# A change to a kernel

A Trainium2 kernel in Tile for eight cores. Each change is traced through the code before it is run; then its result is given, and at the end why.

## The inputs

From the reference program:

~~~python
D_MODEL = 2048
BATCH = 1
SEQ = 256
DEPTH = 1
CTX_LEN = 256
GRID_W = 64
N_BRANCH = 4
BRANCH_W = D_MODEL // N_BRANCH
GROUP_W = 128
N_GROUPS = BRANCH_W // GROUP_W
N_IN_SLICES = 8
IN_W = N_IN_SLICES * BRANCH_W
POOL_WINDOWS = (2, 4, 8, 16)
CHUNK = 128
CONV_W = 4
LRU_C = 8.0
NA_HEADS = N_GROUPS
NA_HEAD_DIM = GROUP_W
NA_WIN_R = 8
NA_WIN_C = 16
D_FF = -(-(8 * D_MODEL) // (3 * 256)) * 256
EPS = 1e-6
NEG_INF = -1e30
kernel_name = "hybrid_pool_sgu_rglru_natten_gated_merge"
_drawn_inputs = setup_float32
def setup_float32(seed: int = 0) -> dict:
    key = jax.random.key(0)
    ks = jax.random.split(key, 32)
    f32 = jnp.float32
    D = D_MODEL
    def nrm(k, shape, std):
        return jax.random.normal(k, shape, f32) * std
    a_c = jax.random.uniform(ks[21], (DEPTH, 2, BRANCH_W), f32, 0.9, 0.999)
    a_base = a_c ** (1.0 / LRU_C)
    return {
        "x": nrm(ks[0], (BATCH, SEQ, D), 1.0),
        "c": nrm(ks[1], (BATCH, D), 1.0),
        "ctx": nrm(ks[2], (BATCH, CTX_LEN, D), 1.0),
        "c_ctx": nrm(ks[3], (D,), 1.0),
        "w_mod": nrm(ks[4], (DEPTH, D, 6 * D), 0.5 * D ** -0.5),
        "b_mod": nrm(ks[5], (DEPTH, 6 * D), 0.02),
        "g_mix": 1.0 + nrm(ks[6], (DEPTH, D), 0.02),
        "g_ffn": 1.0 + nrm(ks[7], (DEPTH, D), 0.02),
        "g_final": 1.0 + nrm(ks[8], (D,), 0.02),
        "w_in": nrm(ks[9], (DEPTH, D, IN_W), D ** -0.5),
        "w_pool": nrm(ks[10], (DEPTH, N_GROUPS, GROUP_W, GROUP_W), GROUP_W ** -0.5),
        "pool_scale": 1.0 + nrm(ks[11], (DEPTH, BRANCH_W), 0.1),
        "gmlp_ln_g": 1.0 + nrm(ks[12], (DEPTH, BRANCH_W), 0.02),
        "w_sp": nrm(ks[13], (DEPTH, N_GROUPS, CHUNK, CHUNK), CHUNK ** -0.5),
        "b_sp": 1.0 + nrm(ks[14], (DEPTH, N_GROUPS, CHUNK), 0.1),
        "conv_w": nrm(ks[15], (DEPTH, CONV_W, BRANCH_W), CONV_W ** -0.5),
        "conv_b": nrm(ks[16], (DEPTH, BRANCH_W), 0.02),
        "w_rg": nrm(ks[17], (DEPTH, 2, N_GROUPS, GROUP_W, GROUP_W), GROUP_W ** -0.5),
        "b_rg": nrm(ks[18], (DEPTH, 2, BRANCH_W), 0.1),
        "w_ig": nrm(ks[19], (DEPTH, 2, N_GROUPS, GROUP_W, GROUP_W), GROUP_W ** -0.5),
        "b_ig": nrm(ks[20], (DEPTH, 2, BRANCH_W), 0.1),
        "lru_lam": jnp.log(a_base) - jnp.log1p(-a_base),
        "rpb": nrm(ks[22], (DEPTH, NA_HEADS, 2 * NA_WIN_R - 1, 2 * NA_WIN_C - 1), 0.1),
        "w_branch": nrm(ks[23], (DEPTH, N_BRANCH, BRANCH_W, D), BRANCH_W ** -0.5),
        "w_gate": nrm(ks[24], (DEPTH, D, N_BRANCH, D), D ** -0.5),
        "w_out": nrm(ks[25], (DEPTH, D, D), D ** -0.5),
        "w_ffn_gate": nrm(ks[26], (DEPTH, D, D_FF), D ** -0.5),
        "w_ffn_up": nrm(ks[27], (DEPTH, D, D_FF), D ** -0.5),
        "w_ffn_down": nrm(ks[28], (DEPTH, D_FF, D), D_FF ** -0.5),
    }
def setup_float32(seed=0):
    import zlib
    import numpy as np
    out = dict(_drawn_inputs(seed))
    spreads = {}
    factors = {'g_mix': 5.79,
     'g_ffn': 33.597,
     'g_final': 23.021,
     'pool_scale': 14.576,
     'gmlp_ln_g': 67.16,
     'b_sp': 14.015,
     'b_rg': 23.971,
     'b_ig': 20.673,
     'rpb': 200.0,
     'conv_b': 10.387}
    for name, (base, spread) in spreads.items():
        noise = np.random.default_rng([zlib.crc32(name.encode()), seed]).standard_normal(out[name].shape)
        drawn = base * np.exp(spread * noise) if base else spread * noise
        out[name] = __import__('jax').numpy.asarray(drawn.astype(out[name].dtype))
    for name, factor in factors.items():
        out[name] = (out[name] * factor).astype(out[name].dtype)
    return out
def setup_inputs():
    return {k: jnp.asarray(v).astype(jnp.bfloat16) for k, v in setup_float32(0).items()}
~~~

## The kernel

This version passes the check below. Parts that the changes do not touch are left out, as marked.

~~~python
from contextlib import ExitStack
from concourse import mybir
import concourse.bass as bass
AF = mybir.ActivationFunctionType
OP = mybir.AluOpType
BF = mybir.dt.bfloat16
F32 = mybir.dt.float32
ET = mybir.EngineType
AX = ("core_a", "core_b", "hbm")
GX = ("core_a", "core_b")
G8 = [list(range(8))]
EPS = 1e-6
NEG = -1e30
FB = 704
def input_shard_spec():
    return {
        "ctx": (None, AX, None),
        "w_gate": (None, None, None, AX),
        "w_branch": (None, None, None, AX),
        "w_out": (None, None, AX),
        "w_ffn_gate": (None, None, AX),
        "w_ffn_up": (None, None, AX),
# ... lines 23 to 37 left out
def kernel(tc, ins, outs):
    nc = tc.nc
    V, S, PE, PL, SP = nc.vector, nc.scalar, nc.tensor, nc.gpsimd, nc.sync
    es = ExitStack()
    with es:
        p1 = es.enter_context(tc.sbuf_pool(name="p1", bufs=1, reuse_waits="tile"))
        ring = es.enter_context(tc.sbuf_pool(name="ring", bufs=6))
        psp = es.enter_context(tc.psum_pool(name="psp", bufs=8))
        keep = late = fp = p1
        def bank(dt=F32):
            return psp.tile([128, 512] if dt == F32 else [128, 1024], dt, name="ps", tag="ps")
        hx = keep.tile([128, 8, 516], BF, name="hx")
        cx = keep.tile([128, 8, 512], BF, name="cx")
        m1g = keep.tile([128, 8, 4, 2], F32, name="m1g")
        m2g = keep.tile([128, 8, 4], F32, name="m2g")
        stg = keep.tile([128, 8, 4], F32, name="stg")
        ag = [keep.tile([128, 8, 6 + h, 128], BF, name=f"ag{h}") for h in range(2)]
        rx, rc = ag[0][:, :, 0:2, :].rearrange("p r a b -> p r (a b)"), ag[1][:, :, 5:7, :].rearrange("p r a b -> p r (a b)")
        yg = ag[1][:, :, 0:5, :].rearrange("p r a b -> p r (a b)")
        mgg = [hx[:, :, h * 256:h * 256 + 256].rearrange("p r (a b) -> p r a b", a=2) for h in range(2)]
        xg = [cx[:, :, h * 256:h * 256 + 256].rearrange("p r (a b) -> p r a b", a=2) for h in range(2)]
# ... lines 59 to 62 left out
        def send(i, dst, src, a2a=False):
            pat = "R p S f -> S p R f" if a2a else "R p f -> S p R f"
            if len(dst.shape) == 4:
                dst = dst.rearrange("p r a b -> p r (a b)")
            kw = {"rearrange": pat} if a2a else {"repeat": pat}
            incs[i] = (cc.remote_dma_broadcast_einops(dst, src, remote_sem=cc.sems[i], **kw), dst)
        def wait(i):
            inc, dst = incs[i]
            cc.wait_inc(cc.sems[i], inc, acquire=[dst])
# ... lines 72 to 75 left out
        xcn = ring.tile([128, 2, 2048], BF, name="rg", tag="rg")
        xc, xn = xcn[0:64, 0, :], xcn[0:64, 1, :]
        S.dma_start(out=xcn[32:64, 0, :], in_=ins["ctx"][0])
        vr1 = keep.tile([48, 128], BF, name="vr1")
        S.dma_start(out=vr1[0:16, :], in_=rows(ins["c"][0]))
        S.dma_start(out=vr1[16:32, :], in_=rows(ins["c_ctx"][:]))
        S.dma_start(out=vr1[32:48, :], in_=rows(ins["g_mix"][0]))
        ident = keep.tile([128, 128], BF, name="ident")
        PL.memset(ident[:], 0.0)
        PL.affine_select(out=ident[:], in_=ident[:], compare_op=OP.not_equal, fill=1.0, base=0,
                         pattern=[[-1, 128]], channel_multiplier=1)
        epst = keep.tile([128, 1], F32, name="epst")
        V.memset(epst[:], EPS)
        ones = keep.tile([128, 128], BF, name="ones")
        V.memset(ones[:], 1.0)
        tab = keep.tile([128, 3, 8], F32, name="tab")
# ... lines 92 to 96 left out
        cv = keep.tile([128, 3, 1], F32, name="cv")
        V.tensor_copy(cv[:], tab[:, :, bass.ds(pv, 1)])
        hw, hh, fl = cv[:, 0, :], cv[:, 1, :], cv[:, 2, :]
        vr2 = keep.tile([26, 128], BF, name="vr2")
        vr4 = keep.tile([8, 128], BF, name="vr4")
        vr3 = keep.tile([4, 128], BF, name="vr3")
        VC1 = keep.tile([128, 48], F32, name="VC1")
        VC2 = keep.tile([128, 38], F32, name="VC2")
        tiny = keep.tile([128, 2], F32, name="tiny")
        scr = keep.tile([1, 128], BF, name="scr")
        with tc.manual_schedule(engines={ET.PE, ET.SP, ET.Pool, ET.DVE, ET.Activation}):
            nthr = [0]
            def hold(ap):
                i = nthr[0]
                nthr[0] += 1
                SP.dma_start(out=scr[0:1, i * 2:i * 2 + 2], in_=ap[0:1, 0:2])
            hist = []
            def load(out, in_, probe, depth=3):
                if len(hist) >= depth and len(hist) % 2 == 0:
                    hold(hist[-depth])
                SP.dma_start(out=out, in_=in_)
                hist.append(probe)
            wgd = ins["w_gate"][0].rearrange("(k p) n c -> p k n c", p=128)
            gw = [ring.tile([128, 16, 256], BF, name="rg", tag="rg")]
# ... lines 121 to 125 left out
            for i in range(2):
                w = ring.tile([128, 8, 512], BF, name="rg", tag="rg")
# ... lines 128 to 134 left out
            T = st(1) * 1536 + st(2) * 512 + st(4) * 1536 + st(5) * 512 - st(7) * 1024
            offP = nc.s_assert_within(T - st(3) * 1792 - st(6) * 2816 + 1536, 0, 3840, skip_runtime_bounds_check_because=why)
            offQ = nc.s_assert_within(T - st(3) * 2304 - st(6) * 1280 + 768, 0, 3840, skip_runtime_bounds_check_because=why)
            for i, a in ((0, rows(ins["g_ffn"][0])), (16, ins["conv_w"][0]), (20, ins["conv_b"][:, :]),
                         (21, ins["b_rg"][0]), (22, ins["b_ig"][0]), (23, ins["lru_lam"][0]), (24, ins["pool_scale"][:, :]),
                         (25, ins["gmlp_ln_g"][:, :])):
                PL.dma_start(out=vr2[i:i + a.shape[0], :], in_=a)
            S.activation(tiny[:, 0:1], epst[:], AF.Sqrt)
            ss = keep.tile([64, 4], F32, name="ss")
            CUT = 1152
            S.activation(xn[:, 0:CUT], xc[:, 0:CUT], AF.Square, accum_out=ss[:, 0:1])
            V.tensor_tensor_reduce(xn[:, CUT:2048], xc[:, CUT:2048], xc[:, CUT:2048], 1.0, 0.0, OP.mult, OP.add, ss[:, 1:2])
            V.tensor_tensor(ss[:, 2:3], ss[:, 0:1], ss[:, 1:2], op=OP.add)
            S.activation(ss[:, 3:4], ss[:, 2:3], AF.Sqrt, scale=1.0 / 2048, bias=epst[0:64, :])
            V.reciprocal(ss[:, 3:4], ss[:, 3:4])
            for q in range(2):
                V.tensor_scalar(xn[:, q * 1024:q * 1024 + 1024], xc[:, q * 1024:q * 1024 + 1024], ss[:, 3:4], None, op0=OP.mult)
            pst = bank(BF)
            PE.transpose(pst[:, 0:48], vr1[:, :], ident[0:48, 0:48])
            V.tensor_copy(VC1[:], pst[:, 0:48])
            th32 = p1.tile([128, 32], F32, name="th32")
            S.activation(th32[:], VC1[:, 0:32], AF.Tanh, scale=0.5)
            pb = bank(BF)
            for k in range(16):
                PE.transpose(pb[:, k * 64:k * 64 + 64], xn[:, k * 128:k * 128 + 128], ident[0:64, 0:64])
            pbv = pb[:].rearrange("p (k s t) -> p k s t", k=16, s=2)
            xs = p1.tile([128, 16, 32], BF, name="xs", tag="sel")
            cs_ = p1.tile([128, 16, 32], BF, name="cs_", tag="cs")
            V.tensor_copy(xs[:], pbv[:, :, 0, :])
            send(0, hx[:, :, 0:512], xs[:].rearrange("p a b -> p (a b)"))
            sc = keep.tile([128, 2, 16], BF, name="sc")
# ... lines 166 to 168 left out
            wf = p1.tile([128, 16, 2, FB], BF, name="wf")
            win_d = ins["w_in"][0].rearrange("(k p) c -> p k c", p=128)
            winw = wf[:].rearrange("p k u c -> p (k u c)")[:, 0:8192].rearrange("p (k c) -> p k c", k=16)
            def load_win(k0, k1):
                for c, off in ((0, offP), (256, offQ)):
                    SP.dma_start(out=winw[:, k0:k1, c:c + 256], in_=win_d[:, k0:k1, bass.ds(off, 256)])
            load_win(0, 4)
            m1 = p1.tile([128, 4, 2], F32, name="m1")
            negI = p1.tile([128, 128], BF, name="negI")
            PL.memset(negI[:], 0.0)
            for b in (-63, -191):
                PL.affine_select(out=negI[:], in_=negI[:], compare_op=OP.not_equal, fill=1.0, base=b,
                                 pattern=[[1, 128]], channel_multiplier=1)
            D = p1.tile([128, 2, 128], F32, name="D", tag="D")
            PL.iota(D[:], pattern=[[128, 2], [-1, 128]], base=0, channel_multiplier=1,
                    allow_small_or_imprecise_dtypes=True)
            tt = p1.tile([128, 128], F32, name="tt", tag="tt")
            PL.iota(tt[:], pattern=[[1, 128]], base=0, channel_multiplier=0, allow_small_or_imprecise_dtypes=True)
            zc = p1.tile([128, 2, 260], BF, name="zc", tag="zc")
            PL.memset(zc[:], 0.0)
            pm = bank()
            pv2 = bank(BF)
# ... lines 191 to 206 left out
            xo = p1.tile([128, 2, 256], BF, name="xo", tag="lsum")
            SP.dma_start(out=xo[:], in_=ins["x"][0].rearrange("(t p) d -> p t d", p=128)[:, :, bass.ds(pd * 256, 256)])
            wpool = p1.tile([128, 128], BF, name="wpool")
            wsp = p1.tile([128, 128], BF, name="wsp")
            wrg = p1.tile([128, 128], BF, name="wrg")
            wig = p1.tile([128, 128], BF, name="wig")
            bspb = p1.tile([128, 128], BF, name="bspb")
            biasT = p1.tile([128, 4, 64], BF, name="biasT")
            def load256(view):
                w = ring.tile([128, 16, 256], BF, name="rg", tag="rg")
                for q in range(2):
                    load(w[:, q * 8:q * 8 + 8, :], view[:, q * 8:q * 8 + 8, :], w[0:1, q * 8, 0:16])
                return w
# ... lines 220 to 224 left out
            hT = p1.tile([128, 16, 256], BF, name="hT", tag="hT")
            cT = p1.tile([128, 16, 256], BF, name="cT", tag="cT")
            A1 = p1.tile([128, 2, 16], F32, name="A1")
# ... lines 228 to 230 left out
            def modulate(s, ks):
                src, dst = ((hx, hT), (cx, cT))[s]
                for k in ks:
                    o_ = dst[:, k, :].rearrange("p (r t) -> p r t", r=8)
                    i_ = src[:, :, k * 32:k * 32 + 32]
                    bias = m1g[:, k // 4, k % 4, s:s + 1]
                    if k % 3 == 2 and (s == 0 or k > 8):
                        S.activation(o_, i_, AF.Identity, scale=A1[:, s, k:k + 1], bias=bias)
                    else:
                        V.tensor_scalar(o_, i_, A1[:, s, k:k + 1], bias, op0=OP.mult, op1=OP.add)
            modulate(0, range(16))
            S.copy(cs_[:], pbv[:, :, 1, :])
# ... lines 243 to 247 left out
            for rr in range(2):
                src_ = bass.AP(ins["rpb"], (pd & 1) * (-62) + (7 - rr) * 31 - 48, [[1, 64], [31, 4], [1, 64]])
                SP.dma_start(out=biasT[rr * 64:rr * 64 + 64], in_=src_)
            for o_, i_ in ((wsp, ins["w_sp"][0, 0]), (wrg, ins["w_rg"][0, 0, 0]), (wig, ins["w_ig"][0, 0, 0])):
                SP.dma_start(out=o_[:], in_=i_)
            hoff = p1.tile([128, 3], F32, name="hoff")
            V.tensor_scalar(hoff[:, 0:1], hh, 128.0, None, op0=OP.mult)
# ... lines 255 to 258 left out
            cnt = p1.tile([128, 128], F32, name="cnt", tag="cnt")
            rcn = p1.tile([128, 128], F32, name="rcn", tag="rcn")
            lo = p1.tile([128, 128], F32, name="lo", tag="lo")
# ... lines 262 to 265 left out
            bm = p1.tile([128, 2, 128], F32, name="bm", tag="bm")
            band = p1.tile([128, 2, 128], BF, name="band")
            be = p1.tile([128, 2, 128], F32, name="be", tag="be")
# ... lines 269 to 272 left out
            dg = p1.tile([128, 4, 128], BF, name="dg", tag="dg")
            for i in range(4):
                V.tensor_scalar(dg[:, i, :], ident[:], VC2[:, 24 + i:25 + i], None, op0=OP.mult)
            lk = p1.tile([128, 3], F32, name="lk")
            S.activation(lk[:, 0:1], VC2[:, 31:32], AF.Softplus, scale=-1.0)
            V.tensor_scalar(lk[:, 0:1], lk[:, 0:1], -4.0, None, op0=OP.mult)
            V.tensor_scalar(lk[:, 1:3], VC2[:, 29:31], 0.5, None, op0=OP.mult)
# ... lines 280 to 282 left out
            for k in range(16):
                for t in range(2):
                    PE.matmul(px[t][:], hT[:, k, t * 128:t * 128 + 128], winw[:, k, :], start=k == 0, stop=k == 15)
            pc = [bank(), bank()]
            sx = p1.tile([128, 2, 2, 2, 2, 128], BF, name="sx", tag="b4")
            sw = ((pa + 5) >> 3) - ((pa + 2) >> 3)
            for g2 in range(2):
                off = nc.s_assert_within(sw * 256 if g2 == 0 else sw * (-256) + 256, 0, 256,
                                         skip_runtime_bounds_check_because="sw is one bit")
                for t in range(2):
                    S.copy(sx[:, g2, :, 0, t, :], px[t][:, bass.ds(off, 256)].rearrange("p (gb c) -> p gb c", gb=2))
            sxv = sx[:].rearrange("p a b h t c -> p (a b) h (t c)")
            V.tensor_copy(sxv[:, :, 1], sxv[:, :, 0])
            send(3, rx, sx[:].rearrange("p a b h t c -> p (a b h) (t c)"), a2a=True)
            hold(sx[0:1, 1, 1, 1, 1, 0:16])
            gw.append(load256(wgd[:, :, 1, :]))
            gw.append(ring.tile([128, 16, 256], BF, name="rg", tag="rg"))
            load(gw[2][:, 0:8, :], wgd[:, 0:8, 2, :], gw[2][0:1, 0, 0:16])
            for o_, i_ in ((wpool, ins["w_pool"][0, 0]), (bspb, ins["b_sp"][0, 0].partition_broadcast(128))):
                SP.dma_start(out=o_[:], in_=i_)
            modulate(1, range(5, 16))
            for k in range(16):
                for t in range(2):
                    PE.matmul(pc[t][:, 0:256], cT[:, k, t * 128:t * 128 + 128], winw[:, k, 0:256], start=k == 0, stop=k == 15)
            st6 = p1.tile([128, 2, 6], F32, name="st6")
            mv = p1.tile([128, 2, 2], F32, name="mv")
            for t in range(2):
                V.bn_stats(st6[:, t, :], px[t][:])
                V.bn_aggr(mv[:, t, :], st6[:, t, :])
            S.activation(mv[:, :, 1], mv[:, :, 1], AF.Sqrt, bias=epst[:])
            V.reciprocal(mv[:, :, 1], mv[:, :, 1])
            send(15, stg[:], mv[:].rearrange("p a b -> p (a b)"))
            for rr in range(2):
                bt = biasT[rr * 64:rr * 64 + 64]
                PL.affine_select(out=bt[:, :, 0:48], in_=bt[:, :, 0:48], compare_op=OP.is_ge, fill=NEG,
                                 base=-55, pattern=[[0, 4], [1, 48]], channel_multiplier=1)
                PL.affine_select(out=bt[:, :, 16:64], in_=bt[:, :, 16:64], compare_op=OP.is_ge, fill=NEG,
                                 base=54, pattern=[[0, 4], [-1, 48]], channel_multiplier=-1)
            gth = keep.tile([128, 2, 4, 256], BF, name="gth")
            gstate = [0, None]
            def fill(m):
                for _ in range(m):
                    i = gstate[0]
                    if i == 128:
                        return
                    n, cb, k = i // 32, i // 16 % 2, i % 16
                    if k == 0:
                        gstate[1] = bank()
                    PE.matmul(gstate[1][:, 0:256], gw[n][:, k, cb * 128:cb * 128 + 128], hT[:, k, :], start=k == 0, stop=k == 15)
                    if k == 15:
                        S.activation(gth[:, cb, n, :], gstate[1][:, 0:256], AF.Tanh, scale=0.5)
                    gstate[0] += 1
            wait(3)
            wait(15)
            bit = lambda e: nc.s_assert_within(e, 0, 3, skip_runtime_bounds_check_because="three times one bit of pid")
            g3 = bit((pv >> 2) * 3)
            g0 = [nc.s_assert_within((pa >> 2) * (-3) + 3 + i, i, 3 + i, skip_runtime_bounds_check_because="three times one bit of pid")
                  for i in range(3)]
            half = lambda q: nc.s_assert_within((q & 1) * 128, 0, 128, skip_runtime_bounds_check_because="one bit of pid")
            hb, hs = half(pv), half(pa)
            h2 = nc.s_assert_within((pv & 1) * 2, 0, 2, skip_runtime_bounds_check_because="one bit of pid")
            sel = p1.tile([128, 3, 2, 128], BF, name="sel", tag="sel")
            hv = p1.tile([128, 3, 128], BF, name="hv")
            uq = p1.tile([128, 256], BF, name="uq", tag="uq")
            cs = p1.tile([128, 3, 2, 128], BF, name="cs", tag="cs")
            stl = p1.tile([128, 2], F32, name="stl")
            sq = p1.tile([128, 2, 2, 2, 2, 128], BF, name="sq", tag="c4")
            for t in range(2):
                S.copy(sq[:, 0, :, 0, t, :], pc[t][:, 0:256].rearrange("p (gb c) -> p gb c", gb=2))
            V.tensor_copy(sq[:, 0, :, 1].rearrange("p g t c -> p g (t c)"), sq[:, 0, :, 0].rearrange("p g t c -> p g (t c)"))
            V.tensor_copy(sq[:, 1].rearrange("p g h t c -> p (g h t c)"), sq[:, 0].rearrange("p g h t c -> p (g h t c)"))
            send(5, rc, sq[:].rearrange("p x g h t c -> p (x g h) (t c)"), a2a=True)
            V.tensor_copy(sel[:].rearrange("p k t c -> p k (t c)"), rx[:, bass.ds(g3, 3), :])
            wait(5)
            hold(sq[0:1, 1, 1, 1, 1, 0:16])
            load(gw[2][:, 8:16, :], wgd[:, 8:16, 2, :], gw[2][0:1, 8, 0:16])
            for i, a in ((0, bmod[bass.ds(pd * 4 + 48, 4), :]), (4, bmod[bass.ds(pd * 2 + 32, 2), :]), (6, bmod[bass.ds(pd * 2 + 80, 2), :])):
                SP.dma_start(out=vr4[i:i + a.shape[0], :], in_=a)
            gw.append(load256(wgd[:, :, 3, :]))
            wb = load256(ins["w_branch"][0].rearrange("n (k p) c -> p (n k) c", p=128))
            ssw = []
            for i in range(2):
                w = ring.tile([128, 8, 512], BF, name="rg", tag="rg")
                for q in range(2):
                    k0 = i * 8 + q * 4
                    load(w[:, q * 4:q * 4 + 4, :], wmod[:, k0:k0 + 4, bass.ds(pd * 512 + 6144, 512)], w[0:1, q * 4, 0:16])
                ssw.append(w)
            for i in range(2):
                S.copy(hv[:, i, :], rx[:, bass.ds(g0[2 * i], 1), bass.ds(hs, 128)].rearrange("p o c -> p (o c)"))
            S.copy(uq[:], rx[:, bass.ds(g0[1], 1), :].rearrange("p o c -> p (o c)"))
            S.activation(tiny[:, 1:2], epst[:], AF.Tanh)
            V.tensor_copy(stl[:], stg[:, 6, bass.ds(h2, 2)])
            V.tensor_scalar(hv[:, 2, :], rx[:, 6, bass.ds(hb, 128)], stl[:, 0:1], stl[:, 1:2], op0=OP.subtract, op1=OP.mult)
            kT = p1.tile([128, 512], BF, name="kT", tag="kT")
            qT = p1.tile([128, 128], BF, name="qT")
            zv = p1.tile([128, 512], BF, name="zv", tag="zv")
            wspT = p1.tile([128, 128], BF, name="wspT")
            uT = p1.tile([128, 128], BF, name="uT")
            gl = p1.tile([128, 256], BF, name="gl", tag="gl")
            glh = p1.tile([128, 2, 256], BF, name="glh")
            lg = p1.tile([128, 256], BF, name="lg", tag="lg")
            gq = p1.tile([128, 256], F32, name="gq")
            nmx = p1.tile([128, 3], F32, name="nmx")
            pr = p1.tile([128, 512], BF, name="pr", tag="pr")
            prT = p1.tile([128, 4, 128], BF, name="prT", tag="prT")
            ys = p1.tile([128, 640], BF, name="ys", tag="ys")
            sg = p1.tile([128, 128], F32, name="sg", tag="tt")
            po = p1.tile([128, 128], BF, name="po")
            lrA = p1.tile([128, 4, 512], F32, name="lrA", tag="cT")
            lrB = p1.tile([128, 4, 512], F32, name="lrB", tag="lrB")
            thr, thi, t2, aa = (lrA[:, i, :] for i in range(4))
            av, sqt, hf, hbk = (lrB[:, i, :] for i in range(4))
            X, C = slice(256, 512), slice(0, 256)
            def conv(s, w):
                for i in range(4):
                    PE.matmul(pz[:, w], dg[:, i, :], zc[:, s, i:i + 256], start=i == 0, stop=i == 3)
                S.activation(zv[:, w], pz[:, w], AF.Identity, bias=VC2[:, 28:29])
            def lru_gates(w):
                PE.matmul(pR[:, w], wrg[:], zv[:, w], start=True, stop=True)
                PE.matmul(pI[:, w], wig[:], zv[:, w], start=True, stop=True)
                S.activation(thr[:, w], pR[:, w], AF.Tanh, scale=0.5, bias=lk[:, 1:2])
                S.activation(av[:, w], thr[:, w], AF.Exp, scale=lk[:, 0:1], bias=lk[:, 0:1])
                S.activation(t2[:, w], thr[:, w], AF.Tanh, scale=lk[:, 0:1], bias=lk[:, 0:1])
                S.activation(thi[:, w], pI[:, w], AF.Tanh, scale=0.5, bias=lk[:, 2:3])
            def lru_v(w):
                V.tensor_tensor(aa[:, w], av[:, w], av[:, w], op=OP.mult)
                V.scalar_tensor_tensor(aa[:, w], aa[:, w], 1.0, t2[:, w], op0=OP.add, op1=OP.mult)
# ... lines 410 to 429 left out
            V.tensor_copy(uT[:], tX[:, 896:1024])
            V.tensor_copy(cs[:].rearrange("p k t c -> p k (t c)"), rc[:, bass.ds(g3, 3), :])
            fill(5)
            lru_gates(X)
            fill(1)
            tC = bank(BF)
            for t in range(2):
                PE.transpose(tC[:, t * 128:t * 128 + 128], cs[:, 0, t, :], ident[:])
            for t in range(2):
                PE.transpose(tC[:, 256 + t * 128:384 + t * 128], cs[:, 1, t, :], ident[:])
            V.tensor_tensor(gq[:], lg[:], lg[:], op=OP.mult)
            V.tensor_copy(zc[:, 0, 2:258], tC[:, 0:256])
# ... lines 442 to 458 left out
            S.activation(pr[:], pS[:], AF.Exp, bias=nmx[:, 0:1], accum_out=nmx[:, 1:2])
            S.activation(gq[:], gq[:], AF.Tanh, scale=0.7978845608028654)
            V.scalar_tensor_tensor(thi[:, C], thi[:, C], 1.0, zv[:, C], op0=OP.add, op1=OP.mult)
            for w in (C, X):
                S.activation(sqt[:, w], aa[:, w], AF.Sqrt, scale=-1.0)
            V.reciprocal(nmx[:, 2:3], nmx[:, 1:2])
            V.tensor_scalar(pr[:], pr[:], nmx[:, 2:3], None, op0=OP.mult)
# ... lines 466 to 475 left out
            S.copy(prT[:].rearrange("p a b -> p (a b)"), pP[:, 0:512])
            S.activation(ys[:, 256:384], pY[:, 128:256], AF.Copy, scale=VC2[:, 32:33])
            V.scalar_tensor_tensor(thi[:, C], thi[:, C], 0.5, sqt[:, C], op0=OP.mult, op1=OP.mult)
            V.tensor_tensor_scan(hbk[:, 0:256][:, ::-1], av[:, 0:256][:, ::-1], thi[:, 0:256][:, ::-1], 0.0, op0=OP.mult, op1=OP.add)
            V.scalar_tensor_tensor(thi[:, X], thi[:, X], 0.5, sqt[:, X], op0=OP.mult, op1=OP.mult)
            V.tensor_tensor_scan(hbk[:, 256:512][:, ::-1], av[:, 256:512][:, ::-1], thi[:, 256:512][:, ::-1], hbk[:, 0:1], op0=OP.mult, op1=OP.add)
            PL.tensor_tensor(hbk[:, X], hbk[:, X], glh[:, 1, :], op=OP.mult)
            V.tensor_tensor_scan(hf, av, thi, 0.0, op0=OP.mult, op1=OP.add)
            fill(28)
            for i in range(4):
                v_ = sel[:, 2, i, :] if i < 2 else cs[:, 2, i - 2, :]
                PE.matmul(pY[:, 0:128], v_, prT[:, i, :], start=i == 0, stop=i == 3)
            S.copy(ys[:, 0:128], pY[:, 0:128])
            V.scalar_tensor_tensor(sg[:], pG[:, 0:128], VC2[:, 33:34], bspb[:], op0=OP.mult, op1=OP.add)
            V.tensor_tensor(ys[:, 128:256], sg[:], uT[:], op=OP.mult)
            V.tensor_tensor(hf[:, X], hf[:, X], glh[:, 0, :], op=OP.mult)
            V.tensor_tensor(ys[:, 384:640], hf[:, X], hbk[:, X], op=OP.add)
            send(4, yg, ys[:])
            fgd = ins["w_ffn_gate"][0].rearrange("(k p) c -> p k c", p=128)
            fud = ins["w_ffn_up"][0].rearrange("(k p) c -> p k c", p=128)
            wfl = [((0, 256), u, k0, k1) for u, k0, k1 in ((0, 0, 4), (0, 4, 8), (1, 0, 8), (0, 8, 16), (1, 8, 16))]
            wfl += [((256, 704), u, q * 8, q * 8 + 8) for q in range(2) for u in range(2)]
            def load_wf(n, free=True):
                for _ in range(n):
                    (c0, c1), u, k0, k1 = wfl.pop(0)
                    o_, i_ = wf[:, k0:k1, u, c0:c1], (fgd, fud)[u][:, k0:k1, c0:c1]
                    if free:
                        SP.dma_start(out=o_, in_=i_)
                    else:
                        load(o_, i_, wf[0:1, k0, u, c0:c0 + 16])
            hold(ys[0:1, 384:400])
            g1w = load256(wmod[:, :, bass.ds(pd * 256 + 4096, 256)])
            wo = ring.tile([128, 16, 256], BF, name="rg", tag="rg")
            def load_wo(q):
                load(wo[:, q * 8:q * 8 + 8, :], ins["w_out"][0].rearrange("(k p) c -> p k c", p=128)[:, q * 8:q * 8 + 8, :], wo[0:1, q * 8, 0:16])
            load_wo(0)
            fill(128)
            xoT = keep.tile([128, 2, 256], BF, name="xoT")
            pb = bank(BF)
            for cb in range(2):
                for t in range(2):
                    PE.transpose(pb[:, cb * 256 + t * 128:cb * 256 + t * 128 + 128], xo[:, t, cb * 128:cb * 128 + 128], ident[:])
            S.copy(xoT[:].rearrange("p a b -> p (a b)"), pb[:, 0:512])
            lsum = p1.tile([128, 4, 256], BF, name="lsum", tag="lsum")
            ygv = yg.rearrange("p (g d) f -> p g d f", d=2)
            gfb = keep.tile([128, 256], BF, name="gfb")
            SP.dma_start(out=gfb[:], in_=ins["g_final"][bass.ds(pd * 256, 256)].partition_broadcast(128))
            def merge(h):
                pmm = [bank(), bank()]
                for n in (0, 1, 3, 2):
                    for cb in range(2):
                        for g in range(4):
                            mov = {0: yg[:, 2 * g + h, 256:384], 1: yg[:, 2 * g + h, 128:256],
                                   3: yg[:, 2 * g + h, 0:128], 2: lsum[:, g, h * 128:h * 128 + 128]}[n]
                            PE.matmul(pmm[cb][:, n * 128:n * 128 + 128], wb[:, n * 4 + g, cb * 128:cb * 128 + 128], mov,
                                      start=g == 0, stop=g == 3)
                prod = p1.tile([128, 2, 4, 128], F32, name="prod", tag="b4")
                md = p1.tile([128, 2, 128], BF, name="md", tag=f"md{h}")
                for cb in range(2):
                    V.scalar_tensor_tensor(prod[:, cb], gth[:, cb, :, h * 128:h * 128 + 128], 1.0,
                                           pmm[cb][:].rearrange("p (n t) -> p n t", n=4), op0=OP.add, op1=OP.mult)
                V.tensor_tensor(prod[:, :, 0:2], prod[:, :, 0:2], prod[:, :, 2:4], op=OP.add)
                V.tensor_tensor(md[:], prod[:, :, 0], prod[:, :, 1], op=OP.add)
                send(6 + h, mgg[h], md[:].rearrange("p a b -> p (a b)"))
                hold(md[0:1, 0, 0:16])
                if h == 0:
                    load_wo(1)
                else:
                    load_wf(2)
            pm2 = bank()
            for j in range(4):
                for k in range(16):
                    PE.matmul(pm2[:, j:j + 1], ssw[k // 8][:, k % 8, j * 128:j * 128 + 128], sc[:, 0, k:k + 1], start=k == 0, stop=k == 15)
            pv4 = bank(BF)
            PE.transpose(pv4[:, 0:8], vr4[:, :], ident[0:8, 0:8])
            V.tensor_copy(VC2[:, 16:24], pv4[:, 0:8])
            m2 = p1.tile([128, 4], F32, name="m2")
            V.scalar_tensor_tensor(m2[:], pm2[:, 0:4], 0.5, VC2[:, 16:20], op0=OP.mult, op1=OP.add)
            send(8, m2g[:], m2[:])
            wait(4)
            V.tensor_tensor(lsum[:], ygv[:, :, 0, 384:640], ygv[:, :, 1, 384:640], op=OP.add)
            merge(0)
            merge(1)
            pm1b = bank()
            for j in range(2):
                for k in range(16):
                    PE.matmul(pm1b[:, j:j + 1], g1w[:, k, j * 128:j * 128 + 128], sc[:, 0, k:k + 1], start=k == 0, stop=k == 15)
            gt1 = p1.tile([128, 2], F32, name="gt1")
            V.scalar_tensor_tensor(gt1[:], pm1b[:, 0:2], 0.5, VC2[:, 20:22], op0=OP.mult, op1=OP.add)
            V.tensor_scalar(gt1[:], gt1[:], 0.5, None, op0=OP.mult)
            wm = bank()
            for _ in range(8):
                PE.matmul(wm[:], ident[:], wb[:, 0:2, :].rearrange("p a b -> p (a b)"), start=True, stop=True)
            xm = [p1.tile([128, 2, 128], BF, name=f"xm{h}") for h in range(2)]
            def outproj(h):
                pq = bank()
                for q in range(2):
                    for cb in range(2):
                        for kb in range(q * 8, q * 8 + 8):
                            PE.matmul(pq[:, cb * 128:cb * 128 + 128], wo[:, kb, cb * 128:cb * 128 + 128],
                                      mgg[h][:, kb // 2, kb % 2, :], start=kb == 0 and cb == 0, stop=kb == 15 and cb == 1)
                for cb in range(2):
                    V.scalar_tensor_tensor(xm[h][:, cb, :], pq[:, cb * 128:cb * 128 + 128], gt1[:, cb:cb + 1],
                                           xoT[:, cb, h * 128:h * 128 + 128], op0=OP.mult, op1=OP.add)
                send(9 + h, xg[h], xm[h][:].rearrange("p a b -> p (a b)"))
                hold(xm[h][0:1, 1, 0:16])
# ... lines 582 to 589 left out
            A2 = p1.tile([128, 16], F32, name="A2")
            V.scalar_tensor_tensor(A2[:], m2f[:, 16:32], 1.0, VC2[:, 0:16], op0=OP.add, op1=OP.mult)
            load_wf(5, False)
            wdt = [ring.tile([128, 16, 256], BF, name="rg", tag="rg") for _ in range(3)]
            wd5 = p1.tile([128, 4, 256], BF, name="wd5")
# ... lines 595 to 600 left out
            wft = p1.tile([128, 16, 2, 64], BF, name="wft", tag="hT")
            bgu = p1.tile([128, 12], F32, name="bgu")
            act = [p1.tile([128, 6, 128], BF, name=f"act{h}", tag=("lsum", "ys")[h]) for h in range(2)]
            xA = [p1.tile([128, 16, 130], BF, name=f"xA{h}", tag=t) for h, t in ((0, "lrB"), (1, "cT"))]
            rB = [p1.tile([128, 128], F32, name=f"rB{h}", tag=("tt", "cnt")[h]) for h in range(2)]
            sqr = [None, None]
            def ffn_in(h):
                V.tensor_copy(xA[h][:, :, 128:129], m2f[:, 0:16].unsqueeze(2))
                for k in range(16):
                    V.tensor_scalar(xA[h][:, k, 0:128], xg[h][:, k // 2, k % 2, :], A2[:, k:k + 1], None, op0=OP.mult)
                sqr[h] = p1.tile([128, 8, 256], BF, name="sqr", tag=("c4", "b4")[h])
                S.activation(sqr[h][:], xg[h].rearrange("p r a b -> p r (a b)"), AF.Square)
            pjk = {}
            def ffn_pair(j0, h, kh):
                if kh == 0:
                    for j in (j0, j0 + 1):
                        pjk[h, j] = bank()
                for u in range(2):
                    for k in range(kh * 8, kh * 8 + 8):
                        for j in (j0, j0 + 1):
                            PE.matmul(pjk[h, j][:, u * 256:u * 256 + 129], wf[:, k, u, j * 128:j * 128 + 128], xA[h][:, k, 0:129],
                                      start=k == 0 and u == 0, stop=k == 15 and u == 1)
            def row_scale(g):
                pr2 = bank()
                for k in range(16):
                    PE.matmul(pr2[:, 0:128], ones[:], sqr[g][:, k // 2, k % 2 * 128:k % 2 * 128 + 128], start=k == 0, stop=k == 15)
                S.activation(rB[g][:], pr2[:, 0:128], AF.Sqrt, scale=1.0 / 2048, bias=epst[:])
                V.reciprocal(rB[g][:], rB[g][:])
            def ffn_up(h, js):
                for j in js:
# ... lines 631 to 642 left out
                    t1 = p1.tile([128, 2, 128], F32, name="t1", tag=("D", "bm")[j % 2])
                    s1 = p1.tile([128, 128], F32, name="s1", tag=("rcn", "lo")[j % 2])
# ... lines 645 to 661 left out
            xmt, gtb = [], p1.tile([128, 256], F32, name="gtb", tag="zc")
            def residual_rows(h):
                pt = bank(BF)
                for cb in range(2):
                    PE.transpose(pt[:, cb * 128:cb * 128 + 128], xm[h][:, cb, :], ident[:])
                t = p1.tile([128, 256], BF, name="xmt", tag=("gl", "lg")[h])
                S.copy(t[:], pt[:, 0:256])
                xmt.append(t)
# ... lines 670 to 675 left out
            def send_act(i, h, q):
                send(i, ag[h][:, :, q * 2:q * 2 + 2, :], act[h][:, q * 2:q * 2 + 2, :].rearrange("p a b -> p (a b)"))
                wait(i)
            def gt2_rows():
                pm3 = bank()
                for j in range(2):
                    for k in range(16):
                        PE.matmul(pm3[:, j:j + 1], g2w[:, k, j * 128:j * 128 + 128], sc[:, 0, k:k + 1], start=k == 0, stop=k == 15)
                g2c = p1.tile([128, 2], F32, name="g2c")
                gt2 = p1.tile([128, 2, 128], BF, name="gt2")
                V.scalar_tensor_tensor(g2c[:], pm3[:, 0:2], 0.5, VC2[:, 22:24], op0=OP.mult, op1=OP.add)
                V.tensor_copy(gt2[:], g2c[:].unsqueeze(2).broadcast_to([128, 2, 128]))
                return gt2
            for q in range(3):
# ... lines 690 to 692 left out
                for h in range(2):
# ... lines 694 to 697 left out
                    if q == 2 and h == 0:
                        hold(act[0][64:65, 5, 0:16])
                        g2w = ring.tile([128, 16, 256], BF, name="rg", tag="rg")
                        for i in range(2):
                            SP.dma_start(out=g2w[:, i * 8:i * 8 + 8, :], in_=wmod[:, i * 8:i * 8 + 8, bass.ds(pd * 256 + 10240, 256)])
                    if q == 0 and h == 1:
                        for u in range(2):
                            PL.tensor_copy(wft[:, :, u, :], wf[:, :, u, 640:704])
            residual_rows(0)
            residual_rows(1)
            S.activation(tiny[:, 0:1], epst[:], AF.Sqrt)
            ob = ring.tile([128, 2, 8, 256], BF, name="rg", tag="rg")
            so = [p1.tile([128, 2, 130], BF, name=f"so{h}") for h in range(2)]
            sm = [p1.tile([128, 4], F32, name=f"sm{h}") for h in range(2)]
            tls = [None, None]
            def down_a(h, cs, o_, rs):
                for r in rs:
                    for j in range(4):
                        PE.matmul(o_, ag[h][:, r, j, :], wdt[r // 3][:, r % 3 * 5 + j, cs], start=r == 0 and j == 0, stop=False)
            def down_b(h, cs, o_):
                for r in range(8):
                    PE.matmul(o_, ag[h][:, r, 4, :], wdt[r // 3][:, r % 3 * 5 + 4, cs], start=False, stop=False)
                for r in range(4):
                    PE.matmul(o_, tls[h][:, r, :], wd5[:, r, cs], start=False, stop=r == 3)
            def tail_sum(h):
                tls[h] = p1.tile([128, 4, 128], BF, name="tl", tag=("pr", "prT")[h])
                agv = ag[h][:, :, 0:6, :].rearrange("p (r e) j t -> p r e j t", e=2)
                V.tensor_tensor(tls[h][:], agv[:, :, 0, 5, :], agv[:, :, 1, 5, :], op=OP.add)
            xn_ = [p1.tile([128, 256], F32, name="xn2", tag=("zv", "kT")[h]) for h in range(2)]
            jk_ = [p1.tile([128, 256], F32, name="jk", tag=("be", "dg")[h]) for h in range(2)]
            def finish_wide(po_):
                cs = [slice(c * 128, c * 128 + 128) for c in range(2)]
                xn, jk = [xn_[0][:, w] for w in cs], [jk_[0][:, w] for w in cs]
                for c in range(2):
                    V.tensor_tensor(xn[c], po_[:, cs[c]], gtb[:, cs[c]], op=OP.mult)
                for c in range(2):
                    V.tensor_tensor(xn[c], xn[c], xmt[0][:, cs[c]], op=OP.add)
                    S.activation(jk[c], xn[c], AF.Square, accum_out=sm[0][:, 2 + c:3 + c])
                for c in range(2):
                    V.tensor_tensor(so[0][:, c, 0:128], xn[c], gfb[:, cs[c]], op=OP.mult)
                    S.activation(so[0][:, c, 128:130], sm[0][:, 2 + c:3 + c].broadcast_to([128, 2]), AF.Copy, scale=0.5)
            def finish_rows(c, po_, i):
                cs = slice(c * 128, c * 128 + 128)
                xn, jk = xn_[1][:, cs], jk_[1][:, cs]
                V.tensor_tensor(xn, po_, gtb[:, cs], op=OP.mult)
                V.tensor_tensor(xn, xn, xmt[1][:, cs], op=OP.add)
                S.activation(jk, xn, AF.Square, accum_out=sm[1][:, 2 + c:3 + c])
                V.tensor_tensor(so[1][:, c, 0:128], xn, gfb[:, cs], op=OP.mult)
                S.activation(so[1][:, c, 128:130], sm[1][:, 2 + c:3 + c].broadcast_to([128, 2]), AF.Copy, scale=0.5)
                send(i, fo[c], so[1][:, c, :])
                wait(i)
            def scale(h):
                parts = [fo0[:].rearrange("p r (c f) -> p r c f", c=2)[:, :, c, :] for c in range(2)] if h == 0 else fo
                for c in range(2):
                    V.tensor_reduce(sm[h][:, c:c + 1], parts[c][:, :, 128:130], axis=mybir.AxisListType.XY, op=OP.add)
                    if c == 0:
                        V.tensor_scalar(sm[h][:, 0:1], sm[h][:, 0:1], 1.0 / 2048, EPS, op0=OP.mult, op1=OP.add)
                S.activation(sm[h][:, 1:2], sm[h][:, 1:2], AF.Sqrt, scale=1.0 / 2048, bias=sm[h][:, 0:1])
                V.reciprocal(sm[h][:, 1:2], sm[h][:, 1:2])
                obv = ob[:, h].rearrange("p r (c f) -> p r c f", c=2)
                for q in range(2):
                    rs_ = slice(q * 4, q * 4 + 4)
                    V.tensor_scalar(obv[:, rs_, 0, :], parts[0][:, rs_, 0:128], sm[h][:, 1:2], None, op0=OP.mult)
                    if q == 0:
                        V.tensor_scalar(obv[:, rs_, 1, :], parts[1][:, rs_, 0:128], sm[h][:, 1:2], None, op0=OP.mult)
                    else:
                        S.activation(obv[:, rs_, 1, :], parts[1][:, rs_, 0:128], AF.Copy, scale=sm[h][:, 1:2])
                    SP.dma_start(out=outs[0][0, h * 128:h * 128 + 128, q * 1024:q * 1024 + 1024], in_=ob[:, h, rs_, :].rearrange("p a b -> p (a b)"))
            C0, C1 = slice(0, 128), slice(128, 256)
            CW = slice(0, 256)
            pd0, pd1 = bank()[:, 0:256], [bank()[:, 0:128] for _ in range(2)]
            down_a(0, CW, pd0, range(7))
            down_a(1, C0, pd1[0], range(7))
            down_a(0, CW, pd0, range(7, 8))
            down_a(1, C0, pd1[0], range(7, 8))
            tail_sum(0)
            down_b(0, CW, pd0)
            down_a(1, C1, pd1[1], range(4))
            gt2 = gt2_rows()
            down_a(1, C1, pd1[1], range(4, 8))
            tail_sum(1)
            pgt = bank()
            for cb in range(2):
                PE.matmul(pgt[:, cb * 128:cb * 128 + 128], gt2[:, cb, :], ident[:], start=True, stop=True)
            S.copy(gtb[:], pgt[:, 0:256])
            down_b(1, C0, pd1[0])
            down_b(1, C1, pd1[1])
            finish_wide(pd0)
            send(13, fo0[:], so[0][:].rearrange("p c f -> p (c f)"))
            wait(13)
            finish_rows(0, pd1[0], 14)
            finish_rows(1, pd1[1], 20)
            hold(so[1][0:1, 1, 128:130])
            scale(0)
            scale(1)
~~~

## The check

Each version is built for the chip and then run in the instruction-level simulator with its race detector on. The run must end, and the outputs must be finite and agree with the reference within bounds. A version can fail by a data race, a semaphore race, a deadlock, NaN or inf, wrong values, a read of memory that it has not written, or a refusal by the build. The simulator fills memory that was never written with NaN and refuses most reads of bytes that still belong to an earlier tile. Tile gives a tile its slot at its first write; tiles of one tag take their slots in the order in which the code first writes them, while other ready work may be reordered; a deadlock over slots is found when the kernel is built.

## Change 1, to the kernel above

~~~diff
--- before.py
+++ after.py
@@ -521,21 +521,22 @@
             gfb = keep.tile([128, 256], BF, name="gfb")
             SP.dma_start(out=gfb[:], in_=ins["g_final"][bass.ds(pd * 256, 256)].partition_broadcast(128))
             def merge(h):
-                pmm = [bank(), bank()]
-                for n in (0, 1, 3, 2):
-                    for cb in range(2):
-                        for g in range(4):
-                            mov = {0: yg[:, 2 * g + h, 256:384], 1: yg[:, 2 * g + h, 128:256],
-                                   3: yg[:, 2 * g + h, 0:128], 2: lsum[:, g, h * 128:h * 128 + 128]}[n]
-                            PE.matmul(pmm[cb][:, n * 128:n * 128 + 128], wb[:, n * 4 + g, cb * 128:cb * 128 + 128], mov,
-                                      start=g == 0, stop=g == 3)
-                prod = p1.tile([128, 2, 4, 128], F32, name="prod", tag="b4")
+                prod = p1.tile([128, 2, 2, 2, 128], F32, name="prod", tag="b4")
                 md = p1.tile([128, 2, 128], BF, name="md", tag=f"md{h}")
-                for cb in range(2):
-                    V.scalar_tensor_tensor(prod[:, cb], gth[:, cb, :, h * 128:h * 128 + 128], 1.0,
-                                           pmm[cb][:].rearrange("p (n t) -> p n t", n=4), op0=OP.add, op1=OP.mult)
-                V.tensor_tensor(prod[:, :, 0:2], prod[:, :, 0:2], prod[:, :, 2:4], op=OP.add)
-                V.tensor_tensor(md[:], prod[:, :, 0], prod[:, :, 1], op=OP.add)
+                for i, ns in enumerate(((0, 1), (3, 2))):
+                    pmm = bank()
+                    for n in ns:
+                        for cb in range(2):
+                            for g in range(4):
+                                mov = {0: yg[:, 2 * g + h, 256:384], 1: yg[:, 2 * g + h, 128:256],
+                                       3: yg[:, 2 * g + h, 0:128], 2: lsum[:, g, h * 128:h * 128 + 128]}[n]
+                                o_ = cb * 256 + n % 2 * 128
+                                PE.matmul(pmm[:, o_:o_ + 128], wb[:, n * 4 + g, cb * 128:cb * 128 + 128], mov,
+                                          start=g == 0, stop=g == 3)
+                    V.scalar_tensor_tensor(prod[:, i], gth[:, :, 2 * i:2 * i + 2, h * 128:h * 128 + 128], 1.0,
+                                           pmm[:].rearrange("p (c n t) -> p c n t", c=2, n=2), op0=OP.add, op1=OP.mult)
+                    V.tensor_tensor(prod[:, i, :, 0], prod[:, i, :, 0], prod[:, i, :, 1], op=OP.add)
+                V.tensor_tensor(md[:], prod[:, 0, :, 0], prod[:, 1, :, 0], op=OP.add)
                 send(6 + h, mgg[h], md[:].rearrange("p a b -> p (a b)"))
                 hold(md[0:1, 0, 0:16])
                 if h == 0:
@@ -734,7 +735,7 @@
                     V.tensor_tensor(xn[c], xn[c], xmt[0][:, cs[c]], op=OP.add)
                     S.activation(jk[c], xn[c], AF.Square, accum_out=sm[0][:, 2 + c:3 + c])
                 for c in range(2):
-                    V.tensor_tensor(so[0][:, c, 0:128], xn[c], gfb[:, cs[c]], op=OP.mult)
+                    PL.tensor_tensor(so[0][:, c, 0:128], xn[c], gfb[:, cs[c]], op=OP.mult)
                     S.activation(so[0][:, c, 128:130], sm[0][:, 2 + c:3 + c].broadcast_to([128, 2]), AF.Copy, scale=0.5)
             def finish_rows(c, po_, i):
                 cs = slice(c * 128, c * 128 + 128)
@@ -774,12 +775,13 @@
             down_b(0, CW, pd0)
             down_a(1, C1, pd1[1], range(4))
             gt2 = gt2_rows()
-            down_a(1, C1, pd1[1], range(4, 8))
+            down_a(1, C1, pd1[1], range(4, 6))
             tail_sum(1)
             pgt = bank()
             for cb in range(2):
                 PE.matmul(pgt[:, cb * 128:cb * 128 + 128], gt2[:, cb, :], ident[:], start=True, stop=True)
             S.copy(gtb[:], pgt[:, 0:256])
+            down_a(1, C1, pd1[1], range(6, 8))
             down_b(1, C0, pd1[0])
             down_b(1, C1, pd1[1])
             finish_wide(pd0)
~~~

### Trace

1. Hunks in order.
 - merge: the two `pmm` banks, one per `cb`, become one bank per branch pair `i`. `prod` goes from [128,2,4,128] to [128,2,2,2,128] F32, same tag "b4". Two wide products and two adds become, per pair, one product and one add, plus a final add into `md`.
 - finish_wide: the multiply into `so[0][:, c, 0:128]` moves from V to PL.
 - down phase: `down_a(1, C1, pd1[1], range(4, 8))` is split. Rows 4 and 5 stay in place, and rows 6 and 7 go after the `pgt` matmuls and `S.copy(gtb[:], ...)`.

2. Does each branch meet its own gate? The offset is `o_ = cb * 256 + n % 2 * 128`. For i=0, n=0 with cb=0 lands at 0, n=1 with cb=0 at 128, n=0 with cb=1 at 256, and n=1 with cb=1 at 384. The view "p (c n t) -> p c n t" reads them as [c][n]. `gth[:, :, 0:2, ...]` has axes cb, n and holds n=0,1. For i=1 the order is (3, 2): n=3 goes to 128 and n=2 to 0. `gth[:, :, 2:4]` gives n=2 first and n=3 second. The swapped issue order leaves no swap in the bank, so the pairs match.

3. Are the sums still complete? Before, n0+n2 and n1+n3 were formed and then added. Now `prod[:, i, :, 0] += prod[:, i, :, 1]` forms n0+n1 and n2+n3, and `md` adds `prod[:, 0, :, 0]` to `prod[:, 1, :, 0]`, each [128,2,128]. All is F32 until the bf16 store in `md`. Only rounding order differs. The in-place add has output and first input on identical addresses, not a shifted overlap, so no element is read after another element's write.

4. PSUM accumulation: four groups share a bank, each with `start=g == 0`. By the Trainium skill's PSUM page, `first_mm` clears written bits over the bank, not data, and this hurts only a group still open. In the first bank, the cb=0 group of n=0 ends at g=3 before cb=1 of n=0 starts; the last group, n=1 with cb=1, starts after three closed ones. No group is open at another's start, and the product reads data after all 16 matmuls. Columns 0 to 511 are all covered, 2 KiB, one bank.

5. Bank rotation: each `merge` formerly called `bank()` twice, and it still does, once per `i`. The sequence of "ps" tiles keeps its length, and the second is first written after the first. With 8 slots, could the second allocation block on something issued later? It needs an older tile released, whose readers precede it in program order just as before. V reads bank i=0 while PE fills bank i=1; those are different tiles in different banks, so no collision. `merge(1)` follows the same way.

6. Waiting: n=0, 1 and 3 read `yg`, n=2 reads `lsum`. `wait(4)` and the `lsum` add precede `merge(0)`. `wb` and `gth` are read as before, and `fill(128)` has finished all gate groups. No wait was removed.

7. `prod` bytes: 2·2·2·128·4 = 4096 per partition, equal to the old 2·4·128·4. The slot of "b4" is unchanged; `sqr` for h=1 needs 8·256·2 = 4096 and still fits. The first write of `prod` now comes after fewer matmuls, and its old occupant, `sx`, was last read by `send(3)` and its `hold`. The tile release covers that.

8. Operand legality of the new product: `prod[:, i]` is 512 contiguous floats and `pmm` is 512 contiguous floats. `gth[:, :, 2i:2i+2, h*128:...]` has steps 1024, 256, 1 with counts 2, 2, 128. These do not merge, since 2·256 = 512 is not 1024, so it needs three free dimensions where the old one needed two. Is that allowed for a scalar_tensor_tensor with an immediate? The Trainium skill's page on scalar operands names a layout of three 3-D patterns for the tensor-tensor form and says that layout has no immediate; it does not give the layout of this instruction. A narrower layout would be refused by the build. The printed lines do not decide this, so it stays the open risk. Only one tensor input is PSUM, which is legal.

9. The PL multiply: `xn[c]` is the F32 SBUF tile under tag "zv", `gfb` is bf16 SBUF, and the output is bf16 SBUF. No PSUM operand appears; the PSUM read `po_` remains on V. The mixed-dtype form already occurs in `PL.tensor_tensor(hbk[:, X], hbk[:, X], glh[:, 1, :], op=OP.mult)`.

10. Ordering around it: V writes `xn[c]`, S reads it for Square, PL reads it; two reads do not conflict. PL writes columns 0 to 127 and S writes 128 to 129 of each `c`. `send(13, fo0[:], so[0]...)` reads all 260 columns. Its source is an ordinary tile access, so its producers on PL and S are both tracked dependencies; Tile places the semaphores. PL's earlier work, such as the `wft` copy, needs nothing from this send, so no cycle arises.

11. The split in the down phase: rows 0 to 3, then `gt2_rows`, then 4 and 5, then `pgt`, then 6 and 7. `start=r == 0 and j == 0` fires only in the first call for `pd1[1]`, and `pgt` and `pm3` are other tiles in other banks, so their `start` does not clear the bits of `pd1[1]`. `down_b(1, C1, ...)` still comes after row 7 and carries `stop=r == 3` on the last matmul. Rows 0 to 7 times j 0 to 3 each appear once: 4+2+2.

12. Could PE stall for ever on `pgt`? Its operand `gt2` comes from V ops inside `gt2_rows`, issued before `tail_sum(1)`. `S.copy(gtb[:])` needs only `pgt` and the "zc" slot, whose old `zc` readers finished at the convolution. The later matmuls need nothing from that copy. Weights `wdt[2]` for r=6,7 (indices 0 to 9) are used earlier by h=0 too. `gtb` is written before `finish_wide` reads it.

13. Weighing: indexing, banks, accumulation and order all close. The riskiest new access is the three-dimensional `gth` operand of the immediate-scalar product; its values and shape agree, by the [c][n] view of `pmm`, and only an encoding limit not stated could refuse it. The forecast is a pass, with a build refusal as the chief alternative.

Verdict before the run: it passes the check (chance of passing: 62 in 100).

### Result

The version was refused by the build.

~~~text
AssertionError: scalar_tensor_tensor: in0 lowers to [[2048, 128], [1024, 2], [256, 2], [1, 128]], which has 3 free dimensions of more than one element; the compiler back end takes at most two besides the partition dimension (contiguous dimensions merge: slice or rearrange the operand so that they do, or issue one scalar_tensor_tensor per outer index) (the compiler back end: "ScalarTensorTensor instruction requires 2D or 3D inputs")
~~~

## Why change 1 failed

Another version passed the same check. Against the failing version:

~~~diff
--- before.py
+++ after.py
@@ -318,7 +318,7 @@
                                  base=-55, pattern=[[0, 4], [1, 48]], channel_multiplier=1)
                 PL.affine_select(out=bt[:, :, 16:64], in_=bt[:, :, 16:64], compare_op=OP.is_ge, fill=NEG,
                                  base=54, pattern=[[0, 4], [-1, 48]], channel_multiplier=-1)
-            gth = keep.tile([128, 2, 4, 256], BF, name="gth")
+            gth = keep.tile([128, 4, 2, 256], BF, name="gth")
             gstate = [0, None]
             def fill(m):
                 for _ in range(m):
@@ -330,7 +330,7 @@
                         gstate[1] = bank()
                     PE.matmul(gstate[1][:, 0:256], gw[n][:, k, cb * 128:cb * 128 + 128], hT[:, k, :], start=k == 0, stop=k == 15)
                     if k == 15:
-                        S.activation(gth[:, cb, n, :], gstate[1][:, 0:256], AF.Tanh, scale=0.5)
+                        S.activation(gth[:, n, cb, :], gstate[1][:, 0:256], AF.Tanh, scale=0.5)
                     gstate[0] += 1
             wait(3)
             wait(15)
@@ -530,13 +530,14 @@
                             for g in range(4):
                                 mov = {0: yg[:, 2 * g + h, 256:384], 1: yg[:, 2 * g + h, 128:256],
                                        3: yg[:, 2 * g + h, 0:128], 2: lsum[:, g, h * 128:h * 128 + 128]}[n]
-                                o_ = cb * 256 + n % 2 * 128
+                                o_ = n % 2 * 256 + cb * 128
                                 PE.matmul(pmm[:, o_:o_ + 128], wb[:, n * 4 + g, cb * 128:cb * 128 + 128], mov,
                                           start=g == 0, stop=g == 3)
-                    V.scalar_tensor_tensor(prod[:, i], gth[:, :, 2 * i:2 * i + 2, h * 128:h * 128 + 128], 1.0,
-                                           pmm[:].rearrange("p (c n t) -> p c n t", c=2, n=2), op0=OP.add, op1=OP.mult)
-                    V.tensor_tensor(prod[:, i, :, 0], prod[:, i, :, 0], prod[:, i, :, 1], op=OP.add)
-                V.tensor_tensor(md[:], prod[:, 0, :, 0], prod[:, 1, :, 0], op=OP.add)
+                    V.scalar_tensor_tensor(prod[:, i].rearrange("p n c t -> p (n c) t"),
+                                           gth[:, 2 * i:2 * i + 2, :, h * 128:h * 128 + 128].rearrange("p n c t -> p (n c) t"), 1.0,
+                                           pmm[:].rearrange("p (m t) -> p m t", m=4), op0=OP.add, op1=OP.mult)
+                    V.tensor_tensor(prod[:, i, 0], prod[:, i, 0], prod[:, i, 1], op=OP.add)
+                V.tensor_tensor(md[:], prod[:, 0, 0], prod[:, 1, 0], op=OP.add)
                 send(6 + h, mgg[h], md[:].rearrange("p a b -> p (a b)"))
                 hold(md[0:1, 0, 0:16])
                 if h == 0:
~~~

The build refuses the new product in `merge`. Its first input is `gth[:, :, 2 * i:2 * i + 2, h * 128:h * 128 + 128]`, taken from a tile declared `[128, 2, 4, 256]`. A partition row holds 2·4·256 = 2048 elements, cb steps 4·256 = 1024, n steps 256, and t steps 1, with counts 2, 2 and 128. cb and n could merge only if 2·256 equalled 1024, and n and t only if 128 equalled 256. Three free dimensions remain, exactly the pattern in the message. The deciding rule comes from the message: scalar_tensor_tensor takes at most two free dimensions of more than one element.

The old code issued one product per cb, with `gth[:, cb, :, h * 128:h * 128 + 128]`, which is two free dimensions: [256, 4] and [1, 128].

The repair declares `gth` as `[128, 4, 2, 256]` and writes `gth[:, n, cb, :]`. Now n steps 512 and cb 256, and 2·256 = 512, so `"p n c t -> p (n c) t"` merges them into [256, 4]. The PSUM offset becomes `n % 2 * 256 + cb * 128`, and the `prod` views and adds follow the same [n][c] order. The operand itself is now legal, so this cures the fault.

On a chip. The build refuses this version, so no program exists and nothing reaches a chip.

The trace in hindsight. Step 8 reached the right operand and worked out its shape correctly: steps 1024, 256, 1, counts 2, 2, 128, and no merge. It then left the limit as "the open risk", and step 13 called a refusal only the chief alternative and forecast a pass. That assumed, without support, that three free dimensions would be accepted. Nothing printed stated the two-dimension limit. The kernel did hint at it: the old `merge` split this product by cb, and the printed scalar_tensor_tensor calls keep to at most two free dimensions, though that is a hint and not proof. The skill page's "three 3-D patterns" describes `s3s3d3_tt`, which has no immediate, so it could not clear this call.

Step 7 also gave `merge`'s old "b4" occupant as `sx`, last read by `send(3)` and its `hold`; that holds for `merge(0)`. For `merge(1)` the old occupant is the first call's `prod`, whose last reader is the add into `md`.

To carry over. When per-index scalar_tensor_tensor calls are folded into one, lower each operand to steps and counts, merge what is contiguous, and count the free dimensions left: the build takes at most two of more than one element.
